# A change to a kernel

A Trainium2 kernel in Tile. Each change is traced through the code before it is run; then its result is given, and at the end why.

## The inputs

From the reference program:

~~~python
D_MODEL = 2048
BATCH = 1
SEQ = 256
DEPTH = 1
DEC_BATCH = 8
DEC_SEQ = 4
PAST_LEN = 1024
PAGE_SIZE = 128
N_HEADS = 16
N_KV_HEADS = 4
GROUP = N_HEADS // N_KV_HEADS
HEAD_DIM = 64
WINDOW = 128
ROT_DIM = HEAD_DIM // 4
ROPE_THETA = 500000.0
SWA_Q = N_HEADS * HEAD_DIM
SWA_KV = N_KV_HEADS * HEAD_DIM
GLA_HEADS = 4
GLA_DK_TOTAL = D_MODEL // 2
GLA_DV_TOTAL = D_MODEL
GLA_DK = GLA_DK_TOTAL // GLA_HEADS
GLA_DV = GLA_DV_TOTAL // GLA_HEADS
GLA_GATE_RANK = 16
GLA_GATE_NORM = 16.0
GLA_CHUNK = 16
D_FF = 4 * D_MODEL
EPS = 1e-6
SPLITS = (SWA_Q, SWA_KV, SWA_KV, GLA_DK_TOTAL, GLA_DK_TOTAL, GLA_DV_TOTAL, GLA_DV_TOTAL,
          GLA_GATE_RANK, D_MODEL, D_MODEL)
D_IN = sum(SPLITS)
kernel_name = "hybrid_swa_sink_gla_gated_merge_step"
_drawn_inputs = setup_inputs
def setup_inputs(seed: int = 0) -> dict:
    key = jax.random.key(seed)
    ks = jax.random.split(key, 20)
    nrm = lambda k, shape, scale: jax.random.normal(k, shape, jnp.float32) * scale
    w_buf = min(WINDOW, PAST_LEN)
    return {
        "x_prompt": nrm(ks[0], (BATCH, SEQ, D_MODEL), 1.0),
        "x_sample": nrm(ks[1], (DEC_BATCH, DEC_SEQ, D_MODEL), 1.0),
        "cache_swa_k": nrm(ks[2], (DEPTH, DEC_BATCH, w_buf, N_KV_HEADS, HEAD_DIM), 1.0),
        "cache_swa_v": nrm(ks[3], (DEPTH, DEC_BATCH, w_buf, N_KV_HEADS, HEAD_DIM), 1.0),
        "state_gla": nrm(ks[4], (DEPTH, DEC_BATCH, GLA_HEADS, GLA_DK, GLA_DV), 1.0),
        "norm1": 1.0 + nrm(ks[5], (DEPTH, D_MODEL), 0.02),
        "w_in": nrm(ks[6], (DEPTH, D_MODEL, D_IN), D_MODEL ** -0.5),
        "w_a2": nrm(ks[7], (DEPTH, GLA_GATE_RANK, GLA_DK_TOTAL), GLA_GATE_RANK ** -0.5),
        "b_a": nrm(ks[8], (DEPTH, GLA_DK_TOTAL), 0.1),
        "sink": nrm(ks[9], (DEPTH, N_HEADS), 0.5),
        "gla_norm": 1.0 + nrm(ks[10], (DEPTH, GLA_DV), 0.02),
        "p_swa": nrm(ks[11], (DEPTH, SWA_Q, D_MODEL), SWA_Q ** -0.5),
        "p_gla": nrm(ks[12], (DEPTH, GLA_DV_TOTAL, D_MODEL), GLA_DV_TOTAL ** -0.5),
        "w_o": nrm(ks[13], (DEPTH, D_MODEL, D_MODEL), D_MODEL ** -0.5),
        "norm2": 1.0 + nrm(ks[14], (DEPTH, D_MODEL), 0.02),
        "w_up": nrm(ks[15], (DEPTH, D_MODEL, D_FF), D_MODEL ** -0.5),
        "w_down": nrm(ks[16], (DEPTH, D_FF, D_MODEL), D_FF ** -0.5),
        "final_norm": 1.0 + nrm(ks[17], (D_MODEL,), 0.02),
    }
def setup_inputs(seed=0):
    import zlib
    import numpy as np
    out = dict(_drawn_inputs(seed))
    spreads = {}
    factors = {'sink': 24.344, 'gla_norm': 8.0, 'norm2': 3.168, 'final_norm': 7.924}
    for name, (base, spread) in spreads.items():
        noise = np.random.default_rng([zlib.crc32(name.encode()), seed]).standard_normal(out[name].shape)
        drawn = base * np.exp(spread * noise) if base else spread * noise
        out[name] = __import__('jax').numpy.asarray(drawn.astype(out[name].dtype))
    for name, factor in factors.items():
        out[name] = (out[name] * factor).astype(out[name].dtype)
    return out
~~~

## The kernel

This version passes the check below. Parts that the changes do not touch are left out, as marked.

~~~python
from collections import deque
from contextlib import ExitStack
import numpy as np
import concourse.bacc as bacc
import concourse.bass as bass
import concourse.tile as tile
from concourse import mybir
from concourse._compat import with_exitstack
from concourse.bass_utils import run_bass_kernel_spmd
F32 = mybir.dt.float32
F32R = mybir.dt.float32r
AF = mybir.ActivationFunctionType
ALU = mybir.AluOpType
AX = mybir.AxisListType
PSUM = bass.MemoryType.PSUM
P = 128
D = 2048
KT = 16
TP = 256
NB = 8
NS = 4
TS = NB * NS
NT = TP + TS
EPS = 1e-6
GATE = 1.0 / 16.0
RAW = 6
NEG = -1e30
SPL = [1024, 256, 256, 1024, 1024, 2048, 2048, 16, 2048, 2048]
OFF = np.concatenate([[0], np.cumsum(SPL)]).tolist()
QS, KS, VS_, QG, KG, VG, RG, AG, GS, GG = OFF[:10]
def blocks_turned(n):
    return np.arange(32 * 4 * n).reshape(n, 4, 32).transpose(1, 0, 2).ravel()
VALUES, KEYS = blocks_turned(4), blocks_turned(2)
# ... lines 34 to 38 left out
        cols = []
# ... lines 40 to 51 left out
def swa_rows():
    rows = []
    for p in range(2):
        for r in range(4):
            for u in range(2):
                h = (2 * p + u) * 4 + r
                rows.append(np.arange(h * 64, h * 64 + 64))
    return np.concatenate(rows)
ORDER = (["kv", "q0", "q1", "gs0", "gs1", "qk0", "v0", "gs2", "gs3", "qk1", "v1"]
# ... lines 61 to 64 left out
LATER = (2, 1, 0)
def chunks_of(name):
    return 4 if name.startswith("ps") else 8
FIRST = {}
# ... lines 69 to 72 left out
NCHUNK = _n
def constants():
# ... lines 75 to 78 left out
    pos = np.concatenate([np.arange(TP), np.tile(1024 + np.arange(NS), NB)]).astype(f)
# ... lines 80 to 84 left out
    st = np.zeros((P, NT), f)
# ... lines 86 to 93 left out
    row = np.arange(P)
# ... lines 95 to 97 left out
    for pr in range(4):
# ... lines 99 to 104 left out
    c["seg"] = np.tile(np.where(tok < TP, tok % 32 != 0, tok % NS != 0).astype(f), (P, 1))
# ... lines 106 to 113 left out
def step_kernel(ctx: ExitStack, tc: tile.TileContext, a: dict):
    nc = tc.nc
    V, S, G, T, SY = nc.vector, nc.scalar, nc.gpsimd, nc.tensor, nc.sync
    main = ctx.enter_context(tc.tile_pool(name="main", bufs=1))
    pmm = ctx.enter_context(tc.tile_pool(name="pmm", bufs=4, space=PSUM))
    psm = ctx.enter_context(tc.tile_pool(name="psm", bufs=3, space=PSUM))
    pos_ = ctx.enter_context(tc.tile_pool(name="pos", bufs=1, space=PSUM))
    def f(ap):
        return ap.bitcast(F32)
    def bank(name):
        return psm.tile([P, 512], F32, name=name, tag="sm")
    def flat(ap):
        return ap.rearrange("p a b -> p (a b)")
    def mul(out, x, y, eng=V):
        eng.tensor_tensor(out, x, y, ALU.mult)
    def add(out, x, y, eng=V):
        eng.tensor_tensor(out, x, y, ALU.add)
    def sub(out, x, y, eng=V):
        eng.tensor_tensor(out, x, y, ALU.subtract)
    ident = main.tile([P, P], F32, name="ident")
    norms = main.tile([P, 36], F32, name="norms")
    onesr = main.tile([P, P], F32R, name="onesr")
    epst = main.tile([P, 1], F32, name="epst")
    bm = main.tile([P, 32 + NB + 34], F32, name="bm")
    seg = main.tile([P, NT], F32, name="seg")
    zag = main.tile([P, NT], F32R, name="zag")
    rstd1 = main.tile([P, NT], F32, name="rstd1")
    raw0 = main.tile([P, 1024], F32, name="raw", tag="raw", bufs=RAW)
# ... lines 142 to 145 left out
    def big(tag, name, dt=F32, n=KT):
        return main.tile([P, n, NT], dt, name=name, tag=tag)
    def rows(tag, name, n=KT):
        off = 16 * name.startswith(("hl", "yl", "ul", "gl", "h2l"))
        return main.tile([P, n, 320], F32R, name=name, tag=tag)[:, :, off:off + NT]
    def exp_table():
        tc.keep_in_program_order(S.preload_act_table_set("natural_log_exp_and_others"))
    exp_table()
    queues = (deque(), deque())
    credit = [0.0, 0.0]
    def step(q):
        while q:
            try:
                next(q[0])
                return True
            except StopIteration:
                q.popleft()
        return False
    def pump(rates):
        for i, r in enumerate(rates):
            credit[i] += r
            while credit[i] >= 1.0:
                credit[i] -= 1.0
                if not step(queues[i]):
                    credit[i] = 0.0
    def drain(i):
        while step(queues[i]):
            pass
    def wsplit(raw):
        hi = main.tile([P, 512], F32R, name="whi", tag="whi", bufs=5)
        lo = main.tile([P, 512], F32R, name="wlo", tag="wlo", bufs=5)
        S.copy(hi, raw)
        sub(lo, raw, f(hi))
        return hi, lo
    def gemm(name, xh, xl, evac, rate=(), first=None):
        nk = 2 * chunks_of(name)
        ps = [pmm.tile([P, 512], F32, name="mm", tag="mm") for _ in range(4)]
        for c in range(nk // 2):
            if FIRST[name] + c == 0:
                raw = raw0
            else:
                raw = main.tile([P, 1024], F32, name="raw", tag="raw", bufs=RAW)
                if first is not None:
                    first[0](c, raw)
                else:
                    SY.dma_start(raw, a["w"][FIRST[name] + c])
            parts = []
            for s in range(2):
                if first is not None:
                    first[1](2 * c + s)
                parts.append((2 * c + s, *wsplit(raw[:, 512 * s:512 * s + 512])))
            if first is not None:
                first[2](c)
            turns = c == nk // 2 - 1 or c == 0 and first is None
            order = [(i, m) for m in range(4) for i in range(2)] if turns else [(i, m) for i in range(2) for m in range(4)]
            order = [(i, m, j) for i, m in order for j in range(3)]
            if c == 0 and first is not None:
                order = [(i, m, j) for i in range(2) for j in range(3) for m in range(4)]
            for i, m, j in order:
                k, hi, lo = parts[i]
                o, sl = ps[m][:, :NT], slice(m * P, m * P + P)
                T.matmul(o, lhsT=(lo if j == 2 else hi)[:, sl], rhs=xl(k) if j == 1 else xh(k),
                         start=k == 0 and j == 0, stop=k == nk - 1 and j == 2)
                if k == nk - 1 and j == 2:
                    evac(m, o)
            pump(rate)
    def square_sums(accs, ps, start=True, stop=True):
        for i, x in enumerate(accs):
            T.matmul(ps[:, :NT], lhsT=ones, rhs=x, start=start and i == 0, stop=stop and i == len(accs) - 1)
    def rsqrt_mean(accs, n, out, ps, pinned=None):
        square_sums(accs, ps, start=False)
        m = main.tile([P, NT], F32, name="rs_m", tag="rs_m")
        t = main.tile([P, NT], F32, name="rs_t", tag="rs_t")
        ln = S.activation(t, ps[:, :NT], AF.Ln, scale=1.0 / n, bias=epst)
        if pinned:
            tc.keep_in_program_order(ln)
        V.tensor_scalar(m, ps[:, :NT], 1.0 / n, EPS, ALU.mult, ALU.add)
        ex = S.activation(out, t, AF.Exp, scale=-0.5)
        if pinned:
            tc.keep_in_program_order(ex)
        V.scalar_tensor_tensor(t, out, -0.5, out, ALU.mult, ALU.mult)
        mul(t, t, m)
        V.scalar_tensor_tensor(out, t, 1.5, out, ALU.add, ALU.mult)
    def norm_factor(acc, n, out, pinned=False):
        t = main.tile([P, 9, 32], F32, name="nf_t", tag="rs_m")
        V.transpose(t, acc.rearrange("p (a b) -> p a b", b=32))
        w = main.tile([P, 64], F32, name="nf_w", tag="nf")
# ... lines 233 to 240 left out
        keep(S.activation(y[q], s[q], AF.Ln, scale=1.0 / n, bias=epst[q]))
        V.tensor_scalar(m[q], s[q], 1.0 / n, EPS, ALU.mult, ALU.add)
        keep(S.activation(y[q], y[q], AF.Exp, scale=-0.5))
# ... lines 244 to 250 left out
    for tag in ("Za2", "Za1", "Zb1", "whi", "wlo", "Zb3", "Zb2", "Za3", "Za0", "Zb0"):
        if tag[0] == "Z":
            main.tile([P, 4, 320], F32, name="place", tag=tag)
        else:
            main.tile([P, 512], F32R, name="place", tag=tag, bufs=5)
    xn = []
    def x_row(k):
        return xn[0][:, KT:] if k == 0 else xa[:, k]
    def load_x(c, raw):
        k = 2 * c
        if c == 1:
            for i in range(2):
                SY.dma_start(xa[:, k + i], a["x"][:, k + i])
                SY.dma_start(raw[:, 512 * i:512 * i + 512], a["w"][c, :, 512 * i:512 * i + 512])
        else:
            SY.dma_start(xa[:, k:k + 2], a["x"][:, k:k + 2])
            SY.dma_start(raw, a["w"][c])
    def weigh_x(k):
        n1 = xn[0][:, k:k + 1]
        if k == 0:
            V.tensor_scalar(hh[:, k], x_row(k), n1, None, ALU.mult)
        else:
            S.mul(hh[:, k], x_row(k), n1)
        V.scalar_tensor_tensor(hl[:, k], x_row(k), n1, f(hh[:, k]), ALU.mult, ALU.subtract)
    def square_x(c):
        if c == 0:
            acc1.append(early.tile([P, 2, NT], F32, name="acc1"))
            for k in range(2):
                S.activation(acc1[0][:, k], x_row(k), AF.Square)
        else:
            sq = early.tile([P, 2, NT], F32, name="sq", tag="sq", bufs=3)
# ... lines 282 to 288 left out
    H, L = lambda k: hh[:, k], lambda k: hl[:, k]
    def scaled(dst):
        def evac(m, ps):
            mul(dst(m), ps, rstd1)
        return evac
    def low_rank(pool):
        wa = pool.tile([P, KT, 16], F32, name="wa")
        wr = pool.tile([P, KT, 32], F32, name="wr")
        zs = pool.tile([32, NT], F32, name="zs")
        zp = pool.tile([32, 3, NT], F32, name="zp")
# ... lines 299 to 303 left out
        ps = bank("ag")
# ... lines 305 to 317 left out
    kv = main.tile([P, 4, NT], F32, name="swa_kv", tag="Za2")
    qp = [main.tile([P, 4, NT], F32, name=f"swa_q{p}", tag=t) for p, t in ((0, "Za1"), (1, "Zb1"))]
    with tc.tile_pool(name="early", bufs=1) as early:
        xn.append(early.tile([P, KT + NT], F32, name="xn"))
        SY.dma_start(xn[0], a["xn"])
        SY.dma_start(xa[:, 1], a["x"][:, 1])
        wt = early.tile([P, P], mybir.dt.bfloat16, name="warm")
# ... lines 325 to 339 left out
    def rotate(x, tmp, rope):
        V.stream_shuffle(tmp, x, swap)
        mul(tmp, tmp, rope[:, 1])
        mul(x, x, rope[:, 0])
        add(x, x, tmp)
    def swa(pool, dram):
        pd = [dram.tile([4, 32, 4, 192], F32, name=f"pd{i}") for i in range(8)]
        vsd = dram.tile([2, 9, 32, P], F32, name="vsd")
        pds = dram.tile([9, 32, 4, P], F32, name="pds")
        rope = pool.tile([P, 2, NT], F32, name="rope")
        SY.dma_start(flat(rope), a["rope"])
        vt = pool.tile([P, 2, 2, P], F32, name="vt")
        vn = pool.tile([P, 2, P], F32, name="vn")
        V.memset(vn, 0.0)
        sinkb = pool.tile([P, 16], F32, name="sinkb")
        nsinkb = pool.tile([P, 16], F32, name="nsinkb")
        sinkr = pool.tile([P, 2], F32, name="sinkr")
# ... lines 357 to 363 left out
        for p in range(2):
            tmp = main.tile([P, NT], F32, name="rot", tag="zr", bufs=2)
            rotate(kv[:, p], tmp, rope)
        kx = [main.tile([P, 2, 2, TP], F32R, name=f"kx{p}", tag=t) for p, t in ((0, "tt"), (1, "Zb3"))]
# ... lines 368 to 381 left out
        vtb = pool.tile([P, 2, 9, 32], F32, name="vtb", tag="tb")
# ... lines 383 to 391 left out
        def scores(p, r):
            tmp = main.tile([P, NT], F32, name="rot", tag="zr", bufs=2)
            rotate(qp[p][:, r], tmp, rope)
            pr = 4 * p + r
            sc = pool.tile([P, 2, 384], F32, name="sc", tag="sc", bufs=2)
            nm = pool.tile([P, 2, 2], F32, name="nm", tag="nm", bufs=2)
            pp = [bank("score") for u in range(2)]
            for u in range(2):
                us, vs = slice(64 * u, 64 * u + 64), slice(64 - 64 * u, 128 - 64 * u)
                qx = main.tile([P, TP], F32R, name="qx", tag=("rs_m", "rs_t")[u])
                S.copy(qx[us], qp[p][us, r, 0:TP])
                sub(qx[vs], qp[p][us, r, 0:TP], f(qx[us]))
                T.matmul(pp[0][:, 256 * u:256 * u + 256], lhsT=qx[:, 0:P], rhs=kx[p][:, :, u, 0:P], start=True, stop=True)
                for i in range(2):
                    T.matmul(pp[1][:, 256 * u:256 * u + 256], lhsT=qx[:, P:2 * P], rhs=kx[p][:, i, u], start=i == 0, stop=i == 1)
            parts = pp[0].rearrange("p (u i k) -> p u i k", u=2, i=2)
            add(sc[:, :, 0:P], parts[:, :, 1], maskp[:, 0:P].unsqueeze(1).broadcast_to([P, 2, P]))
            for u in range(2):
                for blk, sl, x, y in ((0, slice(0, P), parts[:, u, 0], sc[:, u, 0:P]),
                                      (1, slice(P, 384), pp[1][:, 256 * u:256 * u + 256], maskp[:, P:384])):
                    V.tensor_tensor_reduce(out=sc[:, u, sl], in0=x, in1=y, scale=-0.125,
                                           scalar=nsinkb[:, 2 * pr + u:2 * pr + u + 1], op0=ALU.add, op1=ALU.min,
                                           accum_out=nm[:, blk, u:u + 1])
            return p, pr, sc, nm
        def softmax(p, pr, sc, nm):
            sm = pool.tile([P, 2, 2], F32, name="sm", tag="smt", bufs=2)
            es = pool.tile([P, 2, 2], F32, name="es", tag="es", bufs=2)
            add(es, nm, sinkb[:, 2 * pr:2 * pr + 2].unsqueeze(1).broadcast_to([P, 2, 2]))
            S.activation(flat(es), flat(es), AF.Exp)
            parts = [(u, blk, sl) for u in range(2) for blk, sl in ((0, slice(0, P)), (1, slice(P, 384)))]
            for u, blk, sl in parts:
                S.activation(sc[:, u, sl], sc[:, u, sl], AF.Exp, bias=nm[:, blk, u:u + 1], scale=-1.0,
                             accum_out=sm[:, blk, u:u + 1])
            add(sm, sm, es)
            V.reciprocal(sm, sm)
            for u, blk, sl in parts:
                S.mul(sc[:, u, sl], sc[:, u, sl], sm[:, blk, u:u + 1])
        def turn(p, pr, sc, nm):
            tb = pool.tile([P, 4, 6, 32], F32, name="tb", tag="tb")
            V.transpose(tb.rearrange("p k x c -> p x k c"), flat(sc).rearrange("p (x k c) -> p x k c", x=6, k=4))
            for g in range(4):
                SY.dma_start(pd[pr][:, :, g].rearrange("k a x -> a k x"), tb[32 * g:32 * g + 32].rearrange("p k x c -> p k (x c)"))
            if pr % 2 == 0:
                pts.append((p, pr, []))
            where, tag = ((main, "Zb2"), (main, "Za3"), (pool, "st"), (pool, "scs"))[pr % 4]
            pt = where.tile([P, 4, 2, 3, 32], F32, name=f"pt{pr % 4}", tag=tag)
            pts[-1][2].append(pt)
            SY.dma_start(pt.rearrange("p g u b c -> p (g u b c)"), pd[pr].rearrange("k a g x -> (k a) (g x)"))
        def values(p, pr, sts):
            po = bank("o")
            for i in range(2):
                c = 256 * i
                for cols, blk, src in ((slice(c, c + 256), 0, slice(0, 2)), (slice(c + P, c + 256), 1, slice(2, 3))):
                    for u in range(2):
                        us = slice(64 * u, 64 * u + 64)
                        T.matmul(po[us, cols], lhsT=vt[:, p, blk, us], rhs=sts[i][:, :, u, src].rearrange("p g b c -> p b g c"),
                                 start=blk == 0, stop=blk == 1)
            both = po.rearrange("p (a b) -> p a b", a=2)
            S.copy(oh[:, pr:pr + 2, 0:TP], both)
            sub(ol[:, pr:pr + 2, 0:TP], both, f(oh[:, pr:pr + 2, 0:TP]))
        pts = []
        for p in range(2):
            for r in range(4):
                now = scores(p, r)
                yield
                if r % 2 == 1 and len(pts) == 2:
                    values(*pts.pop(0))
                yield
                softmax(*now)
                turn(*now)
                yield
        kc = [main.tile([P, 4, 288], F32, name=f"kc{p}", tag=t) for p, t in ((0, "Zb2"), (1, "Za3"))]
        vc = [main.tile([P, NB, P], F32, name=f"vc{p}", tag=t) for p, t in ((0, "Zb3"), (1, "tt"))]
        for p in range(2):
            SY.dma_start(kc[p][:, :, 0:TP], a["kc"][p].rearrange("p (a b) c -> p a (b c)", a=4))
            S.copy(kc[p][:, :, TP:NT], kv[:, p, TP:NT].unsqueeze(1).broadcast_to([P, 4, TS]))
        yield
        for p in range(2):
            SY.dma_start(vc[p], a["vc"][p])
        yield
        yield
        values(*pts.pop(0))
        yield
        sc = pool.tile([P, 4, 288], F32, name="scs", tag="scs")
        nm = pool.tile([P, 4], F32, name="nms")
        qn = pool.tile([P, 2, 4, 32], F32, name="qn")
        for p in range(2):
            V.tensor_copy(qn[:, p].rearrange("p a (r c) -> p a r c", r=4),
                          qp[p][:, :, TP:NT].rearrange("p r (a c) -> p a r c", a=4))
        sm = pool.tile([P, 4], F32, name="sms")
        es = pool.tile([P, 4], F32, name="ess")
        pp = [bank("scs") for _ in range(3)] + [pos_.tile([P, 512], F32, name="scs", tag="pos")]
        for pr0 in (0, 2):
            for p in range(2):
                for u in range(2):
                    for i in range(2):
                        g, us = 2 * p + u ^ i, slice(64 * u, 64 * u + 64)
                        T.matmul(pp[pr0 + i][32 * g:32 * g + 32, :NT], lhsT=qn[us, p, pr0 + i], rhs=kc[p][us, pr0 + i],
                                 start=True, stop=True)
        yield
        for p in range(2):
            SY.dma_start(a["kcn"][p].rearrange("p (a b) c -> p a (b c)", a=4), kc[p][:, :, 0:TP])
        for pr in range(4):
            V.scalar_tensor_tensor(sc[:, pr], pp[pr][:, :288], 0.125, masks[:, pr], ALU.mult, ALU.add)
        yield
        V.tensor_reduce(nm, sc, AX.X, ALU.max, negate=True)
        nsr = pool.tile([P, 2], F32, name="nsr")
        V.tensor_scalar(nsr, sinkr, -1.0, None, ALU.mult)
        two = lambda x: x.rearrange("p (a b) -> p a b", b=2)
        both = lambda x: x.unsqueeze(1).broadcast_to([P, 2, 2])
        V.tensor_tensor(two(nm), two(nm), both(nsr), ALU.min)
        add(two(es), two(nm), both(sinkr))
        S.activation(es, es, AF.Exp)
        for pr in range(4):
# ... lines 506 to 508 left out
        for pr in range(4):
            S.mul(sc[:, pr], sc[:, pr], sm[:, pr:pr + 1])
        tbs = pool.tile([P, 9, 4, 32], F32, name="tbs", tag="tb")
# ... lines 512 to 515 left out
        st = pool.tile([P, 2, 512], F32, name="sts", tag="st")
        sn = pool.tile([P, 512], F32, name="stn", tag="sc", bufs=2)
# ... lines 518 to 526 left out
        po = bank("os")
# ... lines 528 to 537 left out
        oo = pool.tile([P, 2, 4, 32], F32, name="oo", tag="sc", bufs=2)
# ... lines 539 to 553 left out
    zqk, zv, og, ready, done, shown, last_operands, tiled, late = {}, {}, {}, {}, set(), set(), [], [], []
    def gla_gemms(h, rate):
        zqk[h] = main.tile([P, 4, NT], F32, name=f"zqk{h}", tag=f"Za{h % 2}")
        zv[h] = main.tile([P, 4, NT], F32, name=f"zv{h}", tag=f"Zb{h}")
        def evac(m, ps):
            if m < 2:
                V.scalar_tensor_tensor(zqk[h][:, m], ps, 0.0625, rstd1, ALU.mult, ALU.mult)
            else:
                mul(zqk[h][:, m], ps, rstd1)
        gemm(f"qk{h}", H, L, evac, rate=rate)
        gemm(f"v{h}", H, L, scaled(lambda m: zv[h][:, m]), rate=rate)
    o2 = main.tile([P, KT, 320], F32R, name="o2", tag="SG")
    oh, ol = o2[:, 0:8, 0:NT], o2[:, 8:16, 16:16 + NT]
    with tc.tile_pool(name="swa", bufs=1) as spool, tc.tile_pool(name="turned", bufs=1, space=bass.MemoryType.DRAM) as turned:
        RS = (1.05,)
        ya = big("YA", "ya")
        queues[0].append(swa(spool, turned))
        gemm("q1", H, L, scaled(lambda m: qp[1][:, m]), rate=RS)
        gemm("gs0", H, L, scaled(lambda m: ya[:, m]), rate=RS)
        gemm("gs1", H, L, scaled(lambda m: ya[:, 4 + m]), rate=RS)
        gla_gemms(0, RS)
        drain(0)
    gpool = ctx.enter_context(tc.tile_pool(name="gla", bufs=1))
    qm = gpool.tile([P, 2, 288], F32, name="qm")
    dec = gpool.tile([P, 4, 2, NB], F32, name="dec")
    kdk = gpool.tile([P, 4, 2, TS], F32, name="kdk")
    dram = ctx.enter_context(tc.tile_pool(name="values", bufs=1, space=bass.MemoryType.DRAM))
    vd = [dram.tile([TS, 512], F32, name=f"vd{h}") for h in range(4)]
    vtd = [dram.tile([NB, 32, 512], F32, name=f"vtd{h}") for h in range(4)]
    kdd = [dram.tile([NB, 32, 256], F32, name=f"kdd{h}") for h in range(4)]
    kept = {h: [dram.tile([P, 2, 512 if i < 2 else 256], F32, name=f"kept{h}{i}") for i in range(4)] for h in LATER}
    V.memset(qm, 0.0)
    wsel, wsgn = bm[:, 64 + NB:65 + NB], bm[:, 65 + NB:66 + NB]
    def log_sigmoid(ps, w, tag):
        t = gpool.tile([P, w], F32, name="ls", tag=tag)
        S.activation(t, ps, AF.Abs)
        S.activation(t, t, AF.Exp, scale=-1.0)
        S.activation(t, t, AF.Ln, bias=1.0)
        V.scalar_tensor_tensor(t, ps, 0.0, t, ALU.min, ALU.subtract)
        return t
    def running(out, keep, x):
        V.tensor_tensor_scan(out, keep, x, 0.0, ALU.mult, ALU.add)
    def gla(h):
        zq, zk = (lambda t: zqk[h][:, t]), (lambda t: zqk[h][:, 2 + t])
        yield
        vtb = main.tile([P, 9, 4, 32], F32, name="vtb", tag="Za2")
        for m in range(4):
            V.transpose(vtb[:, :, m], zv[h][:, m].rearrange("p (t c) -> p t c", c=32))
        for g in range(4):
            rows_ = vtb[32 * g:32 * g + 32].rearrange("p t m c -> p t (m c)")
            cols = slice(P * g, P * g + P)
            SY.dma_start(vd[h][:, cols], rows_[:, 8])
            SY.dma_start(vtd[h][:, :, cols].rearrange("t a x -> a t x"), rows_[:, 0:8])
        yield
        w2r = gpool.tile([P, 256], F32, name="w2r", tag="vtok")
        w2 = gpool.tile([P, 256], F32R, name="w2")
        SY.dma_start(w2r, a["w2"][h])
        S.copy(w2, w2r)
        sub(w2[64:96], w2r[64:96], f(w2[64:96]))
        V.tensor_scalar(w2[96:128], f(w2[96:128]), wsgn[96:128], None, ALU.mult)
        V.scalar_tensor_tensor(w2[96:128], w2r[96:128], wsel[96:128], f(w2[96:128]), ALU.mult, ALU.add)
        yield
        pfx = gpool.tile([P, 2, NT], F32, name="pfx")
# ... lines 617 to 627 left out
        vt = gpool.tile([P, 2, 512], F32, name="vtok", tag="vtok")
        for blk in range(2):
            SY.dma_start(vt[:, blk], vtd[h][4 * blk:4 * blk + 4].rearrange("t a x -> (t a) x"))
            yield
        o_g = og[h] = main.tile([P, 4, NT], F32, name=f"og{h}", tag=f"Zb{h}")
        ee, ees = [], []
        ktb = gpool.tile([P, NB, 2, 32], F32, name="ktb", tag="F")
        for t in range(2):
            e = main.tile([P, 9, P], F32, name="e", tag=f"Za{2 + t}")
            en = gpool.tile([P, 2, P], F32, name="en", tag="en", bufs=2)
            kd = gpool.tile([P, 2, P], F32, name="kd", tag="kd", bufs=2)
            tot = gpool.tile([P, 1], F32, name="tot", tag="tot", bufs=2)
            cs = gpool.tile([P, 2, 6], F32, name="cs", tag="cs", bufs=2)
# ... lines 641 to 655 left out
            V.tensor_copy(l32[:, :, 1:4:2], px[:, :, 1:4:2])
            running(e[:, 6], ones, las[t][:, P:TP])
            S.activation(flat(en), flat(e[:, 4:6]), AF.Exp, scale=-GATE)
            S.activation(flat(e), flat(e), AF.Exp, scale=GATE)
            yield
            q2 = zq(t)[:, 0:TP].rearrange("p (a b) -> p a b", a=2)
            k2 = zk(t)[:, 0:TP].rearrange("p (a b) -> p a b", a=2)
            mul(e[:, 0], e[:, 0], k2[:, 0])
            mul(e[:, 6], e[:, 6], q2[:, 1])
# ... lines 665 to 671 left out
            mul(kd[:, 1], e[:, 1], k2[:, 1])
            V.tensor_scalar(kd[:, 0], e[:, 0], tot, None, ALU.mult)
            V.transpose(ktb[:, :, t], flat(kd).rearrange("p (b c) -> p b c", c=32))
            yield
            ee.append(e)
            ees.append(en)
        for g in range(4):
            SY.dma_start(kdd[h][:, :, 64 * g:64 * g + 64].rearrange("t a x -> a t x"),
                         ktb[32 * g:32 * g + 32].rearrange("p b t c -> p b (t c)"))
        pa = bank("pa")
        V.memset(pa[:, :448], 0.0)
        def cross(t):
            T.matmul(pa[:, P:2 * P], lhsT=ee[t][:, 0], rhs=ee[t][:, 6], start=t == 0, stop=t == 1)
        def products():
            cross(0)
            for e in ee:
                for r, c in ((0, 64), (64, 384)):
                    l64 = e[:, 2 + r // 64]
                    T.matmul(pa[r:r + 64, c:c + 64], lhsT=l64[:, 0:64], rhs=l64[:, 64:P], start=False, stop=False)
            for e, en in zip(ee, ees):
                for blk in range(2):
                    for i in (0, 32, 64, 96):
                        c = 256 * blk + i
                        T.matmul(pa[i:i + 32, c:c + 32], lhsT=en[:, blk, i:i + 32],
                                 rhs=e[:, 4 + blk, i:i + 32], start=False, stop=False)
            for e in ee:
                for blk in range(2):
                    for i in (0, 64):
                        c = 256 * blk + i + 32
                        T.matmul(pa[i:i + 32, c:c + 32], lhsT=e[:, 7 + blk, i:i + 32],
                                 rhs=e[:, 7 + blk, i + 32:i + 64], start=False, stop=False)
        tiled.append((products, lambda: cross(1)))
        shown.add(h)
        for _ in range(8):
            if tiled:
                yield
        if tiled:
            for work in tiled.pop():
                work()
        yield
        at = [gpool.tile([P, n], F32, name="at", tag="en", bufs=2) for n in (256, P)]
        for x, sl in zip(at, (slice(0, 256), slice(256, 384))):
            S.copy(x, pa[:, sl])
        S.copy(at[1][0:64, 64:P], pa[64:P, 384:448])
        for x, n in zip(at, (256, P)):
            G.affine_select(out=x, in_=x, pattern=[[1, n]], compare_op=ALU.is_ge, fill=0.0, base=0, channel_multiplier=-1)
        yield
        parts = h < 3
        kdt = gpool.tile([P, 2, 256], F32R if parts else F32, name="kdt", tag="B")
        if parts:
            kdl = [gpool.tile([P, 256], F32R, name="kdl", tag="kd", bufs=2) for _ in range(2)]
        for blk in range(2):
            SY.dma_start(f(kdl[blk]) if parts else kdt[:, blk], kdd[h][4 * blk:4 * blk + 4].rearrange("t a x -> (t a) x"))
        if parts:
            yield
            for blk in range(2):
                S.copy(kdt[:, blk], f(kdl[blk]))
                sub(kdl[blk], f(kdl[blk]), f(kdt[:, blk]))
            vh = main.tile([P, 2, 512], F32R, name="vh", tag="tt")
            vl = []
            for blk in range(2):
                S.copy(vh[:, blk], vt[:, blk])
                for c in (slice(0, 256), slice(256, 512)):
                    lo = main.tile([P, 256], F32R, name="vl", tag=("zr", "sr")[blk], bufs=2)
                    sub(lo, vt[:, blk, c], f(vh[:, blk, c]))
                    vl.append(lo)
                yield
            ath, atl = (gpool.tile([P, 256], F32R, name=n) for n in ("ath", "atl"))
# ... lines 740 to 743 left out
        for jj in range(2):
            po = bank("po")
            for j in range(2):
                vsl = slice(P * (2 * jj + j), P * (2 * jj + j) + P)
                o = po[:, 256 * j:256 * j + 256]
                if parts:
                    lo = vl[jj][:, P * j:P * j + P]
                    for i, (x, y) in enumerate(((vh[:, 0, vsl], ath), (vh[:, 0, vsl], atl), (lo, ath))):
                        T.matmul(o, lhsT=x, rhs=y, start=i == 0, stop=False)
                else:
                    T.matmul(o, lhsT=vt[:, 0, vsl], rhs=at[0], start=True, stop=False)
                T.matmul(po[:, 256 * j + P:256 * j + 256], lhsT=vt[:, 1, vsl], rhs=at[1], start=False, stop=True)
            S.copy(o_g[:, 2 * jj:2 * jj + 2, 0:TP], po.rearrange("p (a b) -> p a b", a=2))
            yield
        done.add(h)
        if h == 3:
            last_operands.extend((vt, kdt))
            return
        SY.dma_start(kept[h][0], f(vh))
        for i, lo in enumerate(vl):
            SY.dma_start(kept[h][1][:, i // 2, 256 * (i % 2):256 * (i % 2) + 256], f(lo))
        SY.dma_start(kept[h][2], f(kdt))
        for blk in range(2):
            SY.dma_start(kept[h][3][:, blk], f(kdl[blk]))
        yield
    def gla_sample(h):
        while h not in ready:
            yield
        ps = ready[h][:, :, TP:NT]
        vf = gpool.tile([TS, 512], F32, name="vf")
        SY.dma_start(vf, vd[h])
        yield
        ps4 = ps.rearrange("p a (b c) -> p a b c", c=NS)
        es = gpool.tile([P, 2, 64], F32, name="es")
        ens = gpool.tile([P, 2, TS], F32, name="ens")
        sub(ens.rearrange("p a (b c) -> p a b c", c=NS), ps4[:, :, :, NS - 1:NS].broadcast_to([P, 2, NB, NS]), ps4)
        S.activation(es[:, :, 0:TS], ps, AF.Exp, scale=GATE)
        S.activation(es[:, :, TS:64], ens, AF.Exp, scale=GATE)
        S.activation(ens, ps, AF.Exp, scale=-GATE)
        qi = gpool.tile([P, 2, TS], F32, name="qi")
        kir = gpool.tile([P, 2, TS], F32, name="kir")
        mul(qi, zqk[h][:, 0:2, TP:NT], es[:, :, 0:TS])
        mul(kir, zqk[h][:, 2:4, TP:NT], ens)
        mul(kdk[:, h], zqk[h][:, 2:4, TP:NT], es[:, :, TS:64])
        V.tensor_copy(dec[:, h], es[:, :, NS - 1:TS:NS])
        S.copy(qm.rearrange("p a (b c) -> p a b c", c=36)[:, :, :, 0:NS], qi.rearrange("p a (b c) -> p a b c", c=NS))
        yield
        while h not in shown:
            yield
        def load_states(b0):
            st = []
            for b in range(b0, b0 + 4):
                raw = main.tile([P, 1024], F32, name="raw", tag="raw", bufs=RAW)
                SY.dma_start(raw, a["s0"][h, b])
                st.append(raw)
            return st
        pos = pos_.tile([P, 512], F32, name="pos", tag="pos")
        at2 = gpool.tile([TS, TS], F32, name="at2")
        for b0 in (0, 4):
            st = load_states(b0)
            if b0 == 0:
                pa2 = bank("pa2")
                for t in range(2):
                    T.matmul(pa2[:TS, :TS], lhsT=kir[:, t], rhs=qi[:, t], start=t == 0, stop=t == 1)
                mul(at2, pa2[:TS, :TS], bm[:TS, 0:32])
            beside = tiled.pop() if tiled else (lambda: None, lambda: None)
            beside[0]()
            if b0 == 4:
                for j in range(4):
                    T.matmul(pos[32 * j:32 * j + 32, P * j:P * j + P], lhsT=at2, rhs=vf[:, P * j:P * j + P],
                             start=False, stop=False, skip_group_check=True)
            for i in range(0, 4, 2):
                for g in range(2):
                    for t in range(2):
                        r, b = 32 * (2 * g + t), b0 + i + g
                        T.matmul(pos[r:r + 32], lhsT=qm[:, t, 32 * b:32 * b + 32], rhs=st[i + g][:, 512 * t:512 * t + 512],
                                 start=b < 2, stop=b >= NB - 2)
            beside[1]()
            yield
            yield
        ob = gpool.tile([TS, 512], F32, name="ob", tag="F")
        S.copy(ob, pos[0:TS])
        for r in range(1, 4):
            add(ob, ob, pos[32 * r:32 * r + 32])
        yield
        o_g = og[h]
        for d in range(4):
            V.transpose(o_g[32 * d:32 * d + 32, :, TP:NT], ob.rearrange("p (j d c) -> p d j c", j=4, d=4)[:, d])
        yield
        while h not in done:
            yield
        acc = main.tile([P, NT], F32, name="acc_o", tag="acc")
        for i in range(2):
            sq = gpool.tile([P, 2, NT], F32, name="sqo", tag="F")
            S.activation(sq, o_g[:, 2 * i:2 * i + 2], AF.Square)
            if i == 0:
                add(acc, sq[:, 0], sq[:, 1])
            else:
                add(acc, acc, sq[:, 0])
                add(acc, acc, sq[:, 1])
            yield
        rso = main.tile([P, NT], F32, name="rso", tag="rso")
# ... lines 846 to 854 left out
    def start_head(h):
        queues[0].append(gla(h))
        queues[1].append(gla_sample(h))
    R = (1.0, 0.7)
# ... lines 859 to 862 left out
        sl = slice(4 * j, 4 * j + 4)
# ... lines 864 to 867 left out
    def ps_evac(j):
        def evac(m, ps):
            mul(ya[:, 4 * j + m], ps, ya[:, 4 * j + m])
        return evac
# ... lines 872 to 884 left out
        sl = slice(4 * j, 4 * j + 4)
        tc.keep_in_program_order(S.activation(flat(sg[:, sl]), flat(sg[:, sl]), AF.Sigmoid))
    gh, gl = {}, {}
    for h in range(4):
        gh[h] = rows(f"Za{(0, 2, 3, 1)[h]}", f"gh{h}", 4)
        tt = main.tile([P, 4, NT], F32, name="tt", tag="tt")
        def rg_gate(m):
            sr = main.tile([P, NT], F32, name="sr", tag=("zr", "sr")[m % 2], bufs=2)
            S.activation(sr, tt[:, m], AF.Sigmoid)
            mul(sr, sr, tt[:, m])
            mul(tt[:, m], og[h][:, m], sr)
            S.copy(gh[h][:, m], tt[:, m])
        def rg_evac(m, ps):
            mul(tt[:, m], ps, rstd1)
            if m == 3:
                for i in range(4):
                    rg_gate(i)
# ... lines 902 to 912 left out
    def pg_evac(j):
        def evac(m, ps):
            i = 4 * j + m
            mul(sg[:, i], ps, sg[:, i])
            add(ya[:, i], sg[:, i], ya[:, i])
            S.copy(yh[:, i], ya[:, i])
            sub(yl[:, i], ya[:, i], f(yh[:, i]))
        return evac
# ... lines 921 to 927 left out
    acc2 = main.tile([P, NT], F32, name="acc2", tag="acc")
    rstd2 = main.tile([P, NT], F32, name="rstd2", tag="rso")
    def square_sum(acc, x, start):
        sq = acc if start else main.tile([P, NT], F32, name="sq", tag="zr", bufs=2)
        S.activation(sq, x, AF.Square)
        if not start:
            add(acc, acc, sq)
    def wo_evac(j):
        def evac(m, ps):
            i = 4 * j + m
            add(x1[:, i], ps, x1[:, i])
            S.mul(h2h[j][:, m], x1[:, i], n2[:, i:i + 1])
            V.scalar_tensor_tensor(h2l[j][:, m], x1[:, i], n2[:, i:i + 1], f(h2h[j][:, m]), ALU.mult, ALU.subtract)
            square_sum(acc2, x1[:, i], i == 0)
        return evac
    def state_updates():
        vb = flat(big("YA", "vb"))[:, 0:4096].rearrange("p (a b) -> p a b", a=2)
        items = [(h, b) for h in range(4) for b in range(NB)]
        def load_values(i):
            h, b = items[i]
            SY.dma_start(vb[:, i % 2], vd[h][4 * b:4 * b + 4].rearrange("a b -> (a b)").unsqueeze(0).broadcast_to([P, 2048]))
        load_values(0)
        paced = tc.keep_in_program_order
        for i, (h, b) in enumerate(items):
            acc = []
            for t in range(2):
                k = lambda n: kdk[:, h, t, NS * b + n:NS * b + n + 1]
                v = lambda n: vb[:, i % 2, 512 * n:512 * n + 512]
                acc.append(gpool.tile([P, 512], F32, name="acc_s", tag="AF"[t]))
                S.mul(acc[t], v(0), k(0))
                for n in range(1, NS):
# ... lines 959 to 962 left out
                    if t == 0 and n == 3:
                        raw = main.tile([P, 1024], F32, name="old", tag="tt")
# ... lines 965 to 974 left out
    def norm2():
        yield
        yield
        norm_factor(acc2, D, rstd2)
        yield
    queues[0].append(norm2())
    acc3 = main.tile([P, NT], F32, name="acc3", tag="acc")
    rstd3 = main.tile([P, NT], F32, name="rstd3", tag="rso")
# ... lines 983 to 985 left out
    def last_parts():
        rest = flat(big("YA", "parts", F32R))
        cut = [rest[:, i:i + n].rearrange("p (a b) -> p a b", a=2)
               for i, n in ((0, 1024), (1024, 1024), (2048, 512), (2560, 512), (3072, 512), (3584, 512))]
        parts[3] = vh, vl, kh3, kl3 = cut[:4]
        free.extend(cut[4:])
        vt, kdt = last_operands
        for hi, lo, x in ((vh, vl, vt), (kh3, kl3, kdt)):
            for blk in range(2):
                S.copy(hi[:, blk], x[:, blk])
                sub(lo[:, blk], x[:, blk], f(hi[:, blk]))
                yield
    def kept_parts():
        for h in LATER:
            parts[h] = []
            for i, x in enumerate(kept[h]):
                if h == 0 and i >= 2:
                    to = free[i - 2]
                else:
                    where, tag = (gpool if (h, i) == (0, 0) else main,
                                  {2: ("Za0", "Zb0", "Za1", "Zb1"), 1: ("Za2", "Zb2", "Za3", "Zb3"), 0: ("vtok", "tt")}[h][i])
                    to = where.tile(list(x.shape), F32R, name="kept", tag=tag)
                parts[h].append(to)
                SY.dma_start(f(to), x)
                yield
    ssq3 = pos_.tile([P, 512], F32, name="ssq3", tag="pos")
    for blk in range(4):
        uh, ul = rows("XH", "uh"), rows("XL", "ul")
        def up_evac(j):
            def evac(m, ps):
                i = 4 * j + m
                r = main.tile([P, NT], F32, name="ur", tag="zr", bufs=2)
                s = main.tile([P, NT], F32, name="us", tag="sr", bufs=2)
                V.scalar_tensor_tensor(r, ps, 0.0, rstd2, ALU.max, ALU.mult)
                S.activation(s, r, AF.Square)
                S.copy(uh[:, i], s)
                sub(ul[:, i], s, f(uh[:, i]))
            return evac
        for j in range(4):
            gemm(f"up{blk}_{j}", lambda k: h2h[k // 4][:, k % 4], lambda k: h2l[k // 4][:, k % 4], up_evac(j),
                 rate=(1 if blk == 0 and j == 0 else 0, 0.96))
        def dn_evac(j):
            def evac(m, ps):
                i = 4 * j + m
                add(x1[:, i], ps, x1[:, i])
                if blk == 3:
                    sq = main.tile([P, NT], F32, name="sqf", tag=("zr", "sr")[m // 2], bufs=2)
                    S.activation(sq, x1[:, i], AF.Square)
                    if j == 3:
                        if m in (1, 2):
                            add(acc3, acc3, last[m - 1])
                        last.append(sq)
                    elif i == 0:
                        V.tensor_copy(acc3, sq)
                    else:
                        add(acc3, acc3, sq)
                    if j < 3:
                        S.mul(x1[:, i], x1[:, i], fn[:, i:i + 1])
            return evac
        for j in range(4):
            if blk == 3 and j == 0:
                drain(1)
                queues[0].append(last_parts())
                queues[0].append(kept_parts())
            gemm(f"dn{blk}_{j}", lambda k: uh[:, k], lambda k: ul[:, k], dn_evac(j), rate=(1, 1.22))
    def last_states(h, t, pst):
        vh, vl, kh, kl = parts[h]
        for i, (blk, k, v) in enumerate((blk, k, v) for blk in range(2) for k, v in ((kh, vh), (kh, vl), (kl, vh))):
            mm = T.matmul(pst, lhsT=k[:, blk, P * t:P * t + P], rhs=v[:, blk], start=i == 0, stop=i == 5)
            if i == 0:
                tc.keep_in_program_order(mm)
        return pst
    square_sums([acc3], ssq3, stop=False)
    rsqrt_mean(last[2:], D, rstd3, ssq3, pinned=True)
    for i, (h, t) in enumerate((h, t) for h in (*LATER, 3) for t in range(2)):
        pst = last_states(h, t, pmm.tile([P, 512], F32, name="mm", tag="mm"))
        so = gpool.tile([P, 512], F32, name="so", tag=("A", "F", "B", "pfx")[i % 4])
        S.copy(so, pst)
        S.dma_start(a["sp"][h, t], so)
    i = 0
    for n in (1, 1, 2, 2, 2, 2, 2, 2, 1, 1):
        sl = slice(i, i + n)
        if i < 12:
            mul(x1[:, sl], x1[:, sl], rstd3.unsqueeze(1).broadcast_to([P, n, NT]))
        else:
            for k in range(i, i + n):
                V.scalar_tensor_tensor(x1[:, k], x1[:, k], fn[:, k:k + 1], rstd3, ALU.mult, ALU.mult)
        SY.dma_start(a["y"][:, sl], x1[:, sl])
        i += n
def pack(w):
    k, n = w.shape
    w = w.reshape(k // 256, 2, P, n // 512, 512)
    return np.ascontiguousarray(w.transpose(3, 0, 2, 1, 4)).reshape(n // 512, k // 256, P, 1024)
# ... lines 1079 to 1092 left out
    up, dn = pack(i["w_up"][0]), pack(i["w_down"][0])
# ... lines 1094 to 1112 left out
OUTS = {
# ... lines 1114 to 1116 left out
def build(arrays):
    nc = bacc.Bacc("TRN2", target_bir_lowering=False, num_devices=1)
    aps = {}
    for n, v in arrays.items():
        aps[n] = nc.dram_tensor(f"in_{n}", v.shape, mybir.dt.from_np(v.dtype), kind="ExternalInput").ap()
    for n, s in OUTS.items():
        aps[n] = nc.dram_tensor(f"out_{n}", s, F32, kind="ExternalOutput").ap()
    with tile.TileContext(nc) as tc:
        step_kernel(tc, aps)
    return nc
# ... lines 1127 to 1147 left out
~~~

## The check

Each version is built for the chip and then run in the instruction-level simulator with its race detector on. The run must end, and the outputs must be finite and agree with the reference within bounds. A version can fail by a data race, a semaphore race, a deadlock, NaN or inf, wrong values, a read of memory that it has not written, or a refusal by the build. The simulator fills memory that was never written with NaN and refuses most reads of bytes that still belong to an earlier tile. Tile gives a tile its slot at its first write; tiles of one tag take their slots in the order in which the code first writes them, while other ready work may be reordered; a deadlock over slots is found when the kernel is built.

## Change 1, to the kernel above

~~~diff
--- before.py
+++ after.py
@@ -177,9 +177,10 @@
         S.copy(hi, raw)
         sub(lo, raw, f(hi))
         return hi, lo
-    def gemm(name, xh, xl, evac, rate=(), first=None):
+    def gemm(name, xh, xl, evac, rate=(), first=None, deep=P):
         nk = 2 * chunks_of(name)
         ps = [pmm.tile([P, 512], F32, name="mm", tag="mm") for _ in range(4)]
+        twin = ps
         for c in range(nk // 2):
             if FIRST[name] + c == 0:
                 raw = raw0
@@ -204,7 +205,9 @@
             for i, m, j in order:
                 k, hi, lo = parts[i]
                 o, sl = ps[m][:, :NT], slice(m * P, m * P + P)
-                T.matmul(o, lhsT=(lo if j == 2 else hi)[:, sl], rhs=xl(k) if j == 1 else xh(k),
+                for at in range(0, P, deep):
+                    r = slice(at, at + deep)
+                    T.matmul(o if at == 0 else twin[m][:, :NT], lhsT=(lo if j == 2 else hi)[r, sl], rhs=(xl(k) if j == 1 else xh(k))[r],
                          start=k == 0 and j == 0, stop=k == nk - 1 and j == 2)
                 if k == nk - 1 and j == 2:
                     evac(m, o)
@@ -1047,7 +1050,7 @@
                 drain(1)
                 queues[0].append(last_parts())
                 queues[0].append(kept_parts())
-            gemm(f"dn{blk}_{j}", lambda k: uh[:, k], lambda k: ul[:, k], dn_evac(j), rate=(1, 1.22))
+            gemm(f"dn{blk}_{j}", lambda k: uh[:, k], lambda k: ul[:, k], dn_evac(j), rate=(1, 1.22), deep=64 if (blk, j) == (0, 0) else P)
     def last_states(h, t, pst):
         vh, vl, kh, kl = parts[h]
         for i, (blk, k, v) in enumerate((blk, k, v) for blk in range(2) for k, v in ((kh, vh), (kh, vl), (kl, vh))):
~~~

### Trace

1. The hunks in order.
 - `gemm` gains `deep=P` and `twin = ps`. The latter is a second name for the same list of four `pmm` tiles (tag "mm", one bank each), not a new allocation.
 - The matmul becomes a loop `for at in range(0, P, deep)` with `r = slice(at, at + deep)`. It slices the partitions of lhsT and rhs and picks `o` or `twin[m][:, :NT]`. Both calls take the same start and stop expressions.
 - The down gemm passes `deep=64` for (blk, j) == (0, 0), that is `dn0_0` only.

2. Do the other gemms keep their behaviour? With deep=128, `range(0, 128, 128)` gives at=0 only, r = 0:128, and output `o`. The operands become `hi[0:128, sl]` and `xh(k)[0:128]`, the same access. The `if k == nk - 1 and j == 2` line stays outside the inner loop, so `evac` runs once per m. The name `at` is local to `gemm` and does not touch the `at` list of `gla`. Nothing changes there.

3. Are the operands of `dn0_0` legal? For at=0, lhsT is `whi[0:64, 128m:128m+128]`, shape [64,128], and rhs is `uh[:, k][0:64]`, [64,288]. For at=64 both start at partition 64, so the row position agrees. 288 fp32 columns are 1152 bytes, inside one 2 KiB bank. `wsplit` wrote all 128 rows of `whi` and `wlo`, and `up_evac` wrote all of `uh[:, i]` and `ul[:, i]` for 16 values of i. No unwritten bytes are read, and no new SBUF or PSUM space is taken.

4. First trip of `dn0_0`: `chunks_of` gives 8, so nk=16. With c=0 and `first is None`, `turns` is true and m is outermost: m=0, i=0, k=0, j=0. Instruction A (rows 0:64) writes `ps[0][:, :288]` with start=True. Instruction B (rows 64:128) writes `twin[0][:, :288]`, which is `ps[0][:, :288]`, also with start=True. Same bank, same four quadrants, same columns. The next pair (j=1) has start=False and again goes 0:64 then 64:128 into that bank.

5. What orders A before B? Both are on TensorE. The row group is the only part of the array position that differs: 0 against 64. The Trainium skill's TensorE page says matmuls on different row groups run concurrently, about 4 ns apart in start, while one of 288 columns streams for 288 cycles, 120 ns at 2.4 GHz. The skill's PSUM page says different row tiles may not access one PSUM bank at the same time, that software must synchronise them, and that two such writes into one bank × quadrant raise the collision error. Starting and completing in program order does not separate writes that overlap in their span.

6. Is there a wait in between? The diff adds none. The framework leaves two TensorE instructions to queue order for one bank, which is exactly insufficient across row tiles; its protection needs a separate PSUM tile per row tile, and `twin = ps` gives one. The conflict stands.

7. Middle trip, c=4, k=8: `turns` is false, m innermost and then j: for each (m, j), rows 0:64 then 64:128, both to `ps[m]`. Every pair repeats the overlap; going on to the next j alternates back to rows 0:64 in the same bank. Last trip, c=7, k=15, j=2: both carry stop=True, and `evac(m, o)` follows both. That read is by another engine and is tracked, so it is not the fault. In all, 384 matmuls replace 192.

8. Does the result suffer even with perfect serial order? B's start=True at k=0, j=0 clears the written bits of the bank and overwrites. A's partial sum, the hi·hi product of rows 0:64 of k=0, is lost for each m. That is 64 of the 8192 terms of outputs 0 to 511, roughly nine percent of the size of that down contribution. Finite, but wrong in `x1[:, 0:4]` and hence in `y`. A second, independent fault.

9. Does earlier code in the kernel contrast? The sample scores use `qn[us, ...]` at row starts 0 and 64 in one bank, but with `g = 2 * p + u ^ i` the two values of u land in different 32-partition quadrants. The new pair shares all four quadrants, so that case offers no cover.

10. Weighing: the bank conflict arises at the very first pair of `dn0_0` and on every schedule, during the run, before any output is compared. The overwritten half sum comes behind it. A group check by the builder on the second start is possible but the printed lines do not show it. The forecast is a PSUM bank conflict between row tiles, with wrong values behind it.

Verdict before the run: it fails with a data race (chance of passing: 2 in 100).

### Result

The version failed with a data race.

~~~text
PsumBankConflict: PSUM bank conflict (core 0): PE WRITE(mm_12898) and the earlier PE WRITE(mm_12898) both use PSUM bank 0, partitions 0-31, and nothing orders them: the earlier instruction is PE instruction #7555 and engine PE is only synchronized with PE instructions through #7536. PSUM collision: two Tensor Engine matmuls from different row tiles (stationary operands at SBUF partitions 0 and 64, tiling mode 64x128) write the same PSUM bank quadrant (partitions 0-127 and 0-127) without ordering. The PE array runs different row tiles of one tiling mode concurrently; on trn2 this is NRT error 1004 (PSUM_COLLISION) at 4 or more fp32 columns per matmul and silently wrong sums at 1-2 columns.
Prior Instruction I-12912 :  PE Matmult wait:S[DVE_49]>=1525 out=[dt.float32@mm_12898_set:[[512, 128], [1, 288]]] in=[dt.float32r@uh_11615_set:[[5120, 64], [1, 288]], dt.float32r@whi_12904_set:[[512, 64], [1, 128]]] start_tensor_calc=True stop_tensor_calc=False tile_size=(64, 128) tile_position=(0, 0) 
Current Instruction I-12913 :  PE Matmult out=[dt.float32@mm_12898_set:[[512, 128], [1, 288]]] in=[dt.float32r@uh_11615_set+327680:[[5120, 64], [1, 288]], dt.float32r@whi_12904_set+32768:[[512, 64], [1, 128]]] start_tensor_calc=True stop_tensor_calc=False tile_size=(64, 128) tile_position=(64, 0) 
~~~

## Trying a fix

Steps 4 to 6 found it: I-12912 at row position 0 and I-12913 at row position 64 both write `mm_12898`, because `twin = ps`. A repair supplies four separate banks for rows 64:128, which also mends step 8's second start, and then adds both halves into `x1`.

~~~diff
--- before.py
+++ after.py
@@ -181,5 +181,5 @@
         nk = 2 * chunks_of(name)
         ps = [pmm.tile([P, 512], F32, name="mm", tag="mm") for _ in range(4)]
-        twin = ps
+        twin = ps if deep == P else [bank("twin") for _ in range(3)] + [pos_.tile([P, 512], F32, name="twin", tag="pos")]
         for c in range(nk // 2):
             if FIRST[name] + c == 0:
@@ -212,4 +212,6 @@
                 if k == nk - 1 and j == 2:
                     evac(m, o)
+                    if deep < P:
+                        evac(m, twin[m][:, :NT])
             pump(rate)
     def square_sums(accs, ps, start=True, stop=True):
~~~

Each row half now owns its bank and its start. All eight banks are taken: four of `pmm`, three of `psm`, one of `pos_`. The printed head work has finished with the last four, and `ssq3` is first written after `dn0_0`. For blk 0 `dn_evac` only adds into `x1`, so a second call completes the sum. The remaining risk is a left-out line that holds an "sm" bank; it looks small. Chance of passing: 90 in 100.

The patched version passed the check.

The run confirms that the build finds room for the four extra banks and that the summed halves agree with the reference; the patched version was not run on a chip. The patch cures the fault and keeps both 64-row halves free to overlap. It gives up the spare PSUM banks during `dn0_0` and adds a second `evac` call per `m`, which suits an evacuation that only adds. That the head work was done with those banks rested partly on left-out lines.

## Why change 1 failed

The deciding rule stands in the Trainium skill's PSUM page: different row tiles may not write one bank × quadrant at once, and software must order them or keep them in separate banks or quadrants. Issue order does neither. Before the change each product was one matmul over all 128 rows, so no two row tiles met in a `pmm` bank.

The second start breaks another rule of that page: it clears the written bits of the whole bank in the quadrants written, so the first half's product is overwritten. One start per bank cures that.

A chip would be harmed too: the message gives error 1004 for such row tiles at 4 or more fp32 columns, and here there are 288.

The trace in hindsight. Steps 4 to 6 decided it and hold. The message's start flags, set on both halves, bear out what steps 4 and 8 say of the repeated start. The recount of steps 7 and 8 holds: 16·4·3 = 192 matmuls become 384, and 64 of 8192 terms are lost per output, with √(64/8192) about 0.09. The result settles step 10's doubt about a builder's group check, since the build let the second start through. Step 8's wrong values were never run to a comparison. The verdict did not rest on left-out lines.

To carry over. When a matmul's contraction is split by partitions into row tiles of one tiling mode, check that different row tiles write different PSUM banks or quadrants, or that a wait or an explicit drain stands wherever a write of one follows a write of the other in the same bank × quadrant. Check also that, where the halves are summed in one bank × quadrant, only the first one issued carries the start flag.
